# A change to a kernel

A Trainium2 kernel in Tile. Each change is traced through the code before it is run; then its result is given, and at the end why.

## The inputs

From the reference program:

~~~python
D_MODEL = 1024
BATCH = 1
SEQ = 512
DEPTH = 1
DEC_BATCH = 8
DEC_SEQ = 8
PAST_LEN = 4096
PAGE_SIZE = 128
CHUNK = 128
D_A = D_MODEL
A_GROUPS = 8
A_GROUP_DIM = D_A // A_GROUPS
EXPAND = 2
D_INNER = EXPAND * D_MODEL
SSD_HEAD_DIM = 64
SSD_HEADS = D_INNER // SSD_HEAD_DIM
SSD_GROUPS = 8
SSD_STATE = 128
CONV_W = 4
CONV_DIM = D_INNER + 2 * SSD_GROUPS * SSD_STATE
SSD_CHUNK = 128
N_MEM = 256
X_HEADS = 4
X_HEAD_DIM = 128
D_X = X_HEADS * X_HEAD_DIM
N_BRANCH = 3
EPS = 1e-6
IN_SIZES = (D_A, D_A, D_A, D_INNER, CONV_DIM, SSD_HEADS, D_X, D_X, N_BRANCH * D_MODEL)
IN_DIM = sum(IN_SIZES)
kernel_name = "hybrid_gmlp_ssd_memattn_step"
_first_inputs = setup_inputs
_narrow_inputs = setup_inputs
~~~

The reference program's inputs, by name, type and shape:

~~~text
x_prompt: float32 [1, 512, 1024]
x_sample: float32 [8, 8, 1024]
mem_prompt: float32 [1, 256, 1024]
cache_mem_k: float32 [1, 8, 256, 4, 128]
cache_mem_v: float32 [1, 8, 256, 4, 128]
state_ssm: float32 [1, 8, 32, 64, 128]
state_conv: float32 [1, 8, 3, 4096]
norm_g: float32 [1, 1024]
w_in: float32 [1, 1024, 13344]
conv_w: float32 [1, 4, 4096]
conv_b: float32 [1, 4096]
dt_bias: float32 [1, 32]
a_log: float32 [1, 32]
d_skip: float32 [1, 32]
ssd_norm_g: float32 [1, 2048]
ln_v_g: float32 [1, 1024]
ln_v_b: float32 [1, 1024]
w_spatial: float32 [1, 8, 128, 128]
b_spatial: float32 [1, 8, 128]
mem_norm_g: float32 [1, 1024]
w_mem_kv: float32 [1, 1024, 1024]
w_proj_a: float32 [1, 1024, 1024]
w_proj_b: float32 [1, 2048, 1024]
w_proj_x: float32 [1, 512, 1024]
w_out: float32 [1, 1024, 1024]
final_norm_g: float32 [1024]
~~~

## The kernel

This version passes the check below. Parts that the changes do not touch are left out, as marked.

~~~python
from contextlib import ExitStack
import concourse.bass as bass
import concourse.tile as tile
from concourse import mybir
from concourse.masks import make_identity
from concourse._compat import with_exitstack
F32 = mybir.dt.float32
F32R = mybir.dt.float32r
I32 = mybir.dt.int32
AF = mybir.ActivationFunctionType
ALU = mybir.AluOpType
AX = mybir.AxisListType
PSUM = bass.MemoryType.PSUM
DRAM = bass.MemoryType.DRAM
P = 128
D = 1024
KD = D // P
TP = 512
TS = 64
T = TP + TS
HT = T // 2
# ... lines 22 to 25 left out
G = 8
# ... lines 27 to 29 left out
RAWW = 608
TW = TP + 192
EPS = 1e-6
O_U, O_V, O_GA, O_Z, O_XBC, O_DT, O_Q, O_GX, O_M = 0, 1024, 2048, 3072, 5120, 9216, 9248, 9760, 10272
MEM = 256
XH = 4
DX = 512
@with_exitstack
def tile_hybrid_step(
    ctx: ExitStack,
    tc: tile.TileContext,
    x_prompt, x_sample, mem_prompt, cache_mem_k, cache_mem_v, state_ssm, state_conv, norm_g, w_in,
    conv_w, conv_b, dt_bias, a_log, d_skip, ssd_norm_g, ln_v_g, ln_v_b, w_spatial, b_spatial,
    mem_norm_g, w_mem_kv, w_proj_a, w_proj_b, w_proj_x, w_out, final_norm_g,
    y_prompt, y_sample, mk_out, mv_out, ssm_p, conv_p, ssm_s, conv_s, gv_out,
):
    nc = tc.nc
    V, S, PE, GP, SY = nc.vector, nc.scalar, nc.tensor, nc.gpsimd, nc.sync
    xp = x_prompt[0]
    xs_ = x_sample.rearrange("b t d -> (b t) d")
    w_in2 = w_in[0]
    cpool = ctx.enter_context(tc.tile_pool(name="const", bufs=1))
    rpool = ctx.enter_context(tc.tile_pool(name="w", bufs=2))
    hpool = ctx.enter_context(tc.tile_pool(name="hn", bufs=1))
    mpool = ctx.enter_context(tc.tile_pool(name="m", bufs=1))
# ... lines 55 to 60 stand in the diff
            bank[k] = stack.enter_context(tc.tile_pool(name=f"ps_{k}{y}", bufs=n, space=PSUM, reuse_waits="tile"))
    def acc_tile():
        return bank["acc"].tile([P, 512], F32, tag="acc", name="acc")
    def y_tile():
        return bank["yps"].tile([P, 512], F32, tag="yps", name="yps")
    def s_tile():
        return bank["sps"].tile([P, 512], F32, tag="sps", name="sps")
    ident = cpool.tile([P, P], F32, name="ident")
    make_identity(nc, ident)
    ones = cpool.tile([P, P], F32, name="ones")
    GP.memset(ones, 1.0)
    bm = cpool.tile([P, P], F32, name="bm")
    bm3 = bm.rearrange("p (b t) -> p b t", t=LS)
    GP.affine_select(out=bm3, in_=ones.rearrange("p (b t) -> p b t", t=LS), pattern=[[-LS, P // LS], [0, LS]],
                     compare_op=ALU.is_ge, fill=0.0, base=0, channel_multiplier=1)
    GP.affine_select(out=bm3, in_=bm3, pattern=[[LS, P // LS], [0, LS]],
                     compare_op=ALU.is_ge, fill=0.0, base=LS - 1, channel_multiplier=-1)
# ... lines 78 to 102 left out
    def load_block(src, r0, nk, cols):
        raw = rpool.tile([P, 2048], F32, tag="wraw", name="wraw").rearrange("p (k c) -> p k c", k=nk)
        o = 0
        for c0, n in cols:
            SY.dma_start(out=raw[:, :, o:o + n],
                         in_=src[r0:r0 + nk * P, c0:c0 + n].rearrange("(k p) c -> p k c", p=P))
            o += n
        return raw
    def wsplit(raw, nk, o, n=P, e=None):
        hi = ws["pool"].tile([P, 1024], F32R, tag="whi", name="whi")[:, 0:nk * n].rearrange("p (k c) -> p k c", k=nk)
        lo = ws["pool"].tile([P, 1024], F32R, tag="wlo", name="wlo")[:, 0:nk * n].rearrange("p (k c) -> p k c", k=nk)
        split(raw[:, :, o:o + n], hi, lo, e)
        return hi, lo
    def gemm(w, nk, xh, xl, n=P, width=HT, halves=2):
        hi, lo = w
        outs = []
        for f in range(halves):
            ps = acc_tile()
            sl = slice(f * width, (f + 1) * width)
# ... lines 122 to 126 left out
            for a, b in [p for t in terms for p in t]:
                PE.matmul(ps[:n, :width], lhsT=a, rhs=b[:, sl], start=(i == 0), stop=(i == last))
# ... lines 129 to 131 left out
    def gemm_half(w, nk, xh, xl, f):
        hi, lo = w
        ps = acc_tile()
        sl = slice(f * HT, (f + 1) * HT)
        n = 0
        for k in range(nk):
            for a, b in ((hi, xh), (hi, xl), (lo, xh)):
                PE.matmul(ps[:, 0:HT], lhsT=a[:, k], rhs=b(k)[:, sl], start=(n == 0), stop=(n == 3 * nk - 1))
                n += 1
        return ps[:, 0:HT], sl
# ... lines 142 to 144 left out
    def gate2(pool, ps, dst):
        for f in range(2):
            th = pool.tile([P, HT], F32, tag="th", name="th", bufs=2)
            S.activation(th, ps[f][:, 0:HT], AF.Tanh, scale=0.5)
            V.scalar_tensor_tensor(dst[:, f * HT:(f + 1) * HT], th, 1.0, ps[f][:, 0:HT], ALU.add, ALU.mult)
# ... lines 150 to 153 left out
    with ExitStack() as stb:
        banks(stb, 4, 1, 3)
        ws["pool"] = stb.enter_context(tc.tile_pool(name="wb", bufs=2))
        pb = stb.enter_context(tc.tile_pool(name="pb", bufs=1))
        xbuf = mpool.tile([P, KD * T], F32, tag="m", name="xbuf")
        grow = pb.tile([KD, P], F32, tag="xdd", name="grow", bufs=2)
        SY.dma_start(out=grow, in_=norm_g[0].rearrange("(q p) -> q p", p=P))
        xts = []
        def x_load(i):
            xt = xbuf[:, i * D:(i + 1) * D] if i < 4 else pb.tile([P, D], F32, tag="h0", name="xt4", bufs=2)
            if i < 4:
                SY.dma_start(out=xt, in_=xp[i * P:(i + 1) * P])
            else:
                SY.dma_start(out=xt[:TS], in_=xs_)
# ... lines 168 to 171 left out
        SY.dma_start(out=rawdt, in_=w_in2[:, O_DT:O_DT + H].rearrange("(k p) c -> p k c", p=P))
        x_load(3)
        x_load(4)
        wx0 = load_block(w_in2, 0, KD, [(O_XBC, 256)])
        junk = pb.tile([P, D], F32, tag="zs", name="junk", bufs=1)
# ... lines 177 to 181 left out
        for tiles in ((0, 1, 2), (3, 4)):
# ... lines 183 to 186 left out
            for a, i in enumerate(tiles):
                m = TS if i == 4 else P
                S.activation(junk[:m], xts[i][:m], AF.Square, accum_out=ss[:m, a:a + 1])
            q = rsqrt_(pb, ss[:, 0:n], 1.0 / D, EPS, "BT", root=True)
            for a, i in enumerate(tiles):
                m = TS if i == 4 else P
                V.tensor_scalar_mul(xts[i][:m], xts[i][:m], q[:m, a:a + 1])
            c0 = tiles[0] * P
            w = 3 * P if n == 3 else P + TS
            for k in range(KD):
                ps = s_tile()
                for a, i in enumerate(tiles):
                    m = TS if i == 4 else P
# ... lines 200 to 203 left out
        m_sb = mpool.tile([P, KD, T], F32, tag="m", name="m_sb")
# ... lines 205 to 210 left out
        S.activation(onesn, ones, AF.Copy, scale=1.0 / 1024.0)
        sel = pb.tile([P, 2, 3, 32], F32, tag="raw", name="sel", bufs=2)
# ... lines 213 to 218 left out
        SY.dma_start(out=vrow[0:16], in_=ssd_norm_g[0].rearrange("(q p) -> q p", p=P))
        SY.dma_start(out=vrow[16:48], in_=conv_b[0].rearrange("(q p) -> q p", p=P))
        cwrow = pb.tile([P, P], F32, tag="hT", name="cwrow", bufs=2)
        SY.dma_start(out=cwrow, in_=conv_w[0].rearrange("k (q p) -> (k q) p", p=P))
        dtb = pb.tile([H, 1], F32, name="dtb")
        SY.dma_start(out=dtb, in_=dt_bias[0].rearrange("(h o) -> h o", o=1))
        alog = pb.tile([P, H], F32, name="alog")
        SY.dma_start(out=alog, in_=a_log[0:1].to_broadcast([P, H]))
        dsk = pb.tile([P, H], F32, name="dsk")
        SY.dma_start(out=dsk, in_=d_skip[0:1].to_broadcast([P, H]))
# ... lines 229 to 241 left out
        wdt = wsplit(rawdt, KD, 0, H)
        ps = gemm(wdt, KD, xh, xl, n=H)
        dtF = pb.tile([H, TPAD], F32, tag="xs", name="dtF", bufs=2)
        V.memset(dtF[:, T:TPAD], 0.0)
        evac2(ps, lambda p, sl: S.activation(dtF[:, sl], p[:H], AF.Identity, bias=dtb[:, 0:1]))
# ... lines 247 to 250 left out
        dtr = pb.tile([P, HC], F32, tag="cacc", name="dtr", bufs=2)
        V.tensor_copy(dtr, tps[:, 0:HC])
        tmp = pb.tile([P, 3, HC], F32, tag="cacc", name="tmp", bufs=2)
        sa, sb, sc = tmp[:, 0], tmp[:, 1], tmp[:, 2]
        V.scalar_tensor_tensor(sa, dtr, -1.0, dtr, ALU.mult, ALU.max)
        S.activation(sa, sa, AF.Exp, scale=-1.0)
# ... lines 257 to 277 left out
        acs = pb.tile([P, HC], F32, tag="cacc", name="acs", bufs=2)
# ... lines 279 to 288 left out
        aF = pb.tile([H, TPAD], F32, tag="xs", name="aF", bufs=2)
        eF = pb.tile([H, TPAD], F32, tag="xs", name="eF", bufs=2)
# ... lines 291 to 296 left out
        a_scr = dpool.tile([H, T], F32, name="a_scr")
        e_scr = dpool.tile([H, T], F32, name="e_scr")
        SY.dma_start(out=a_scr, in_=aF[:, 0:T])
        SY.dma_start(out=e_scr, in_=eF[:, 0:T])
# ... lines 301 to 303 left out
        PE.matmul(rps[:, 64:128], lhsT=sel4, rhs=tri_bd[:, 0:TS], start=True, stop=True)
        w3 = pb.tile([96, 2, H], F32, name="w3")
        bm4 = pb.tile([96, 4], F32, name="bm4")
        tri4 = pb.tile([P, TS], F32, name="tri4")
# ... lines 308 to 319 left out
        for r in range(4):
            st = pb.tile([24, 1024], F32, tag="h0", name="st", bufs=2)
            SY.dma_start(out=st, in_=sconv[:, r * 1024:(r + 1) * 1024])
# ... lines 323 to 327 left out
        st_ = [dict() for _ in range(G)]
# ... lines 329 to 331 left out
        def conv_job(g, ci):
            d = st_[g]
            q = (2 * g, 2 * g + 1, 16 + g, 24 + g)[ci]
            k = {}
            def load():
                if ci == 0:
                    d["w"] = wx0 if g == 0 else load_block(w_in2, 0, KD, [(O_XBC + 256 * g, 256)])
                elif ci == 2:
                    d["w2"] = load_block(w_in2, 0, KD, [(O_XBC + 2048 + P * g, P), (O_XBC + 3072 + P * g, P)])
            def prep():
                k["w"] = wsplit(d["w" if ci < 2 else "w2"], KD, (ci % 2) * P)
            def half(f):
                ps, _ = gemm_half(k["w"], KD, xh, xl, f)
                if f == 0:
                    if ci == 0:
                        d["xs"] = pb.tile([P, 3, TW], F32, tag="xs", name="xs", bufs=2)
                        d["C"] = pb.tile([P, T], F32, tag="C", name="C", bufs=2)
                        d["cg"] = pb.tile([P, 4, 27], F32, tag="cg", name="cg", bufs=2)
                    raw = k["raw"] = pb.tile([P, RAWW], F32, tag="raw", name="raw", bufs=2)
                    smp = raw[:, 515:603].rearrange("p (b t) -> p b t", t=11)
                    GP.memset(raw[:, 0:3], 0.0)
                    GP.tensor_copy(smp[:, :, 0:3], csF[:, q].rearrange("p (b k) -> p b k", k=3))
                    S.copy(raw[:, 3:3 + HT], ps)
                    return
                raw = k["raw"]
                smp = raw[:, 515:603].rearrange("p (b t) -> p b t", t=11)
                S.copy(raw[:, 3 + HT:515], ps[:, 0:TP - HT])
                S.copy(smp[:, :, 3:11], ps[:, TP - HT:HT].rearrange("p (b t) -> p b t", t=LS))
                cg = d["cg"][:, ci]
                V.tensor_copy(cg[:, 0:3], raw[:, 512:515])
                V.tensor_copy(cg[:, 3:27].rearrange("p (b k) -> p b k", k=3), smp[:, :, 8:11])
                n = 600
                a = pb.tile([P, n], F32, tag="cacc", name="cacc", bufs=2)
                S.activation(a[:, 0:n], raw[:, 0:n], AF.Identity, scale=cwh[:, 0, q:q + 1], bias=cbh[:, q:q + 1])
                for i in range(1, 4):
                    V.scalar_tensor_tensor(a[:, 0:n], raw[:, i:i + n], cwh[:, i, q:q + 1], a[:, 0:n], ALU.mult, ALU.add)
                t_ = raw
                S.activation(t_[:, 0:n], a[:, 0:n], AF.Tanh)
                dst = d["C"] if ci == 3 else d["xs"][:, ci]
# ... lines 371 to 373 left out
                if ci == 3:
                    V.scalar_tensor_tensor(dst[:, TP:T].rearrange("p (b t) -> p b t", t=LS), t3, 1.0, a3, ALU.add, ALU.mult)
                else:
                    rows = dst[:, TP:TW].rearrange("p (f r t) -> p f r t", f=2, r=3)
# ... lines 378 to 382 left out
        def conv_out(g):
# ... lines 384 to 389 left out
            for ci, c0 in enumerate((256 * g, 256 * g + P, 2048 + P * g, 3072 + P * g)):
                S.dma_start(out=conv_p[0, 0, :, c0:c0 + P], in_=co[27 * ci:27 * ci + 3])
                S.dma_start(out=cso[:, c0:c0 + P], in_=co[27 * ci + 3:27 * ci + 27])
        def z_job(g, j):
            d = st_[g]
            k = {}
            def load():
                if j == 0:
                    d["wz"] = load_block(w_in2, 0, KD, [(O_Z + 256 * g, 256)])
            def prep():
                k["w"] = wsplit(d["wz"], KD, j * P)
            def half(f):
                if f == 0 and j == 0:
                    d["zs"] = pb.tile([P, 2, T], F32, tag="zs", name="zs", bufs=1)
                ps, sl = gemm_half(k["w"], KD, xh, xl, f)
                th = pb.tile([P, HT], F32, tag="th", name="th", bufs=2)
                S.activation(th, ps, AF.Tanh, scale=0.5)
                V.scalar_tensor_tensor(d["zs"][:, j, sl], th, 1.0, ps, ALU.add, ALU.mult)
            return Job(load, prep, half)
        def start_y(g):
            d = st_[g]
            d["ysb"] = pb.tile([P, 2, T], F32, tag="ysb", name="ysb", bufs=2)
            for j in range(2):
                dc = dcol[:, 2 * g + j:2 * g + j + 1]
                S.activation(d["ysb"][:, j, 0:TP], d["xs"][:, j, 0:TP], AF.Copy, scale=dc)
                S.activation(d["ysb"][:, j, TP:T].rearrange("p (f t) -> p f t", f=2),
                             d["xs"][:, j, TP:TW].rearrange("p (f r t) -> p f r t", f=2, r=3)[:, :, 0], AF.Copy, scale=dc)
            ebc = d["ebc"] = pb.tile([P, 2, T], F32, tag="ebc", name="ebc", bufs=1)
            es = e_scr[4 * g:4 * g + 4, :].rearrange("(j r) t -> r j t", r=2)
            for r in range(2):
                SY.dma_start(out=ebc[64 * r:64 * r + 64], in_=es[r][None].to_broadcast([64, 2, T]))
        def decays(g, c):
            d = st_[g]
            h0_ = 4 * g
            smp = c == 4
            w = TS if smp else P
            e = d["ex", c] = pb.tile([P, 4, P], F32, tag="e", name="e", bufs=3)
            ew = e[:, :, 0:w]
            SY.dma_start(out=ew, in_=a_scr[h0_:h0_ + 4, c * P:c * P + w][None].to_broadcast([P, 4, w]))
            V.tensor_tensor(ew, ew, (tri4 if smp else tri)[:, None, 0:w].to_broadcast([P, 4, w]), ALU.add)
            for h in range(4):
                S.activation(e[:, h, 0:w], e[:, h, 0:w], AF.Exp, bias=nacs[:, c, h0_ + h:h0_ + h + 1])
# ... lines 432 to 440 stand in the diff
                PE.transpose(tp[:, j * P:(j + 1) * P], xs[:, j, c0:c0 + P], ident)
            x4 = tp[:, 0:256].rearrange("p (h d) -> p h d", d=HD)
            xdt = d["xdt", c] = pb.tile([P, 4, HD], F32, tag="xdt", name="xdt", bufs=3)
            V.tensor_tensor(xdt, x4, dt[:, c, h0_:h0_ + 4, None].to_broadcast([P, 4, HD]), ALU.mult)
            if not smp:
                xdd = pb.tile([P, 4, HD], F32, tag="xdd", name="xdd", bufs=2)
                V.tensor_tensor(xdd, x4, wdec[:, c, h0_:h0_ + 4, None].to_broadcast([P, 4, HD]), ALU.mult)
# ... lines 448 to 454 stand in the diff
            xs = st_[g]["xs"]
            tp = s_tile()
            for k in range(3):
                PE.transpose(tp[:96, k * P:(k + 1) * P], xs[:, k, TP + 96:TP + 192], ident)
            stack(g, 1, tp)
        def chunk_cb(g, c):
            d = st_[g]
            xs, CF = d["xs"], d["C"]
            w = TS if c == 4 else P
            c0 = c * P
            e = d.pop(("ex", c))
            ew = e[:, :, 0:w]
            cb = s_tile()
            PE.matmul(cb[:, 0:w], lhsT=xs[:, 2, c0:c0 + P], rhs=CF[:, c0:c0 + w], start=True, stop=True)
            made = V.tensor_tensor(ew, ew, cb[:, None, 0:w].to_broadcast([P, 4, w]), ALU.mult)
            d["e", c] = e, d.pop(("xdt", c)), made
        def y_diag(g, cs):
            d = st_[g]
            yps = y_tile()
            w = TS if cs[0] == 4 else P
# ... lines 475 to 477 left out
            for i, (e, xdt, made) in enumerate(parts):
# ... lines 479 to 492 left out
        def state(g, c):
            d = st_[g]
            h0_ = 4 * g
            xdd, BT = d.pop(("xdd", c)), d.pop(("BT", c))
            sps = s_tile()
            PE.matmul(sps[:, 0:256], lhsT=BT, rhs=xdd.rearrange("p h d -> p (h d)"), start=True, stop=True)
            s4 = sps[:, 0:256].rearrange("p (h d) -> p h d", d=HD)
            hN = d["hT", c] = pb.tile([P, 4, HD], F32, tag="hT", name="hT", bufs=2)
            if c == 0:
                S.copy(hN, s4)
            else:
                V.tensor_tensor(hN, d["hT", c - 1], dec[:, c, h0_:h0_ + 4, None].to_broadcast([P, 4, HD]), ALU.mult)
                V.tensor_tensor(hN, hN, s4, ALU.add)
# ... lines 506 to 513 left out
        def y_off(g, c):
            d = st_[g]
            c0 = c * P
            hT, ysb = d["hT", c - 1], d["ysb"]
            yo = s_tile()
            for j in range(2):
                PE.matmul(yo[:, j * P:(j + 1) * P], lhsT=hT[:, 2 * j:2 * j + 2].rearrange("p h d -> p (h d)"),
                          rhs=d["C"][:, c0:c0 + P], start=True, stop=True)
            t1 = pb.tile([P, 2, P], F32, tag="t1", name="t1", bufs=2)
            V.tensor_tensor(t1, yo[:, 0:256].rearrange("p (j l) -> p j l", j=2), d["ebc"][:, :, c0:c0 + P], ALU.mult)
            ys = ysb[:, :, c0:c0 + P]
            V.tensor_tensor(ys, ys, t1, ALU.add)
        def y_smp(g):
            d = st_[g]
            ysb, yos = d["ysb"], d.pop("yos")
            tp = s_tile()
            for k in range(4):
                PE.transpose(tp[:, k * P:(k + 1) * P], yos[:, k * P:(k + 1) * P], ident)
            for j in range(2):
                yo = bass.AP(tensor=tp.tensor, offset=tp[:, 2 * j * P:2 * j * P + 1].offset,
                             ap=[tp.ap[0], [P, 2], [40, 4], [1, LS]])
                t1 = pb.tile([P, TS], F32, tag="t1", name="t1", bufs=2)
                V.tensor_tensor(t1.rearrange("p (f q l) -> p f q l", f=2, q=4), yo,
                                d["ebc"][:, j, TP:T].rearrange("p (f q l) -> p f q l", f=2, q=4), ALU.mult)
                ys = ysb[:, j, TP:T]
                V.tensor_tensor(ys, ys, t1, ALU.add)
# ... lines 540 to 556 left out
        def h0_load(g, j):
            hd = 4 * g + 2 * j
            h0 = st_[g]["h0", j] = pb.tile([P, NB, NS], F32, tag="h0", name="h0", bufs=2)
            SY.dma_start(out=h0, in_=state_ssm[0, :, hd:hd + 2].rearrange("b r d n -> (r d) b n"))
# ... lines 561 to 581 left out
        def c_h0(g, j):
            d = st_[g]
            CF = d["C"]
# ... lines 585 to 588 left out
            for f in range(2):
                for b in range(4):
                    m = PE.matmul(yo[32 * b:32 * b + 32, f * P:(f + 1) * P], lhsT=CF[:, TP + 32 * f:TP + 32 * f + 32],
# ... lines 592 to 595 left out
        def gate_y(g):
            d = st_[g]
            ysb, zs = d["ysb"], d["zs"]
            yf = ysb.rearrange("p j t -> p (j t)")
            V.tensor_tensor(yf, yf, zs.rearrange("p j t -> p (j t)"), ALU.mult)
            S.activation(zs.rearrange("p j t -> p (j t)"), yf, AF.Square)
            V.scalar_tensor_tensor(zs[:, 0], zs[:, 0], 8.0 * EPS, zs[:, 1], ALU.add, ALU.add)
            qq = pb.tile([P, 2, T], F32R, tag="qq", name="qq", bufs=1)
            split(zs[:, 0], qq[:, 0], qq[:, 1], V)
            d["qq"] = qq
        def norm_y(g):
            d = st_[g]
            ysb, qq = d["ysb"], d["qq"]
            rs = pb.tile([P, T], F32, tag="yos", name="rs", bufs=1)
            for f in range(2):
                sl = slice(f * HT, (f + 1) * HT)
                ms = acc_tile()
                PE.matmul(ms[:, 0:HT], lhsT=onesn, rhs=qq[:, 0, sl], start=True, stop=False)
                PE.matmul(ms[:, 0:HT], lhsT=onesn, rhs=qq[:, 1, sl], start=False, stop=True)
                S.activation(rs[:, sl], ms[:, 0:HT], AF.Ln)
            S.activation(rs, rs, AF.Exp, scale=-0.5)
            for j in range(2):
                q = 2 * g + j
                V.scalar_tensor_tensor(ysb[:, j], ysb[:, j], gh[:, q:q + 1], rs, ALU.mult, ALU.mult)
                t = pb.tile([P, 2, T], F32R, tag="hb", name="hb", bufs=4)
                split(ysb[:, j], t[:, 0], t[:, 1])
                hb[q] = t
        gate_th = {}
# ... lines 624 to 648 stand in the diff
            def load():
                if p % 2 == 0:
                    gate_th["p", r, p // 2] = load_block(w_proj_b[0], r * 512, 4, [(p * 256, 512)])
            def prep():
                k["w"] = wsplit(gate_th["p", r, p // 2], 4, (p % 2) * 256, 256)
            def half(j):
                jj = 2 * p + j
                w = [t[:, :, j * P:(j + 1) * P] for t in k["w"]]
                for f in range(2):
                    ps, sl = gemm_half(w, 4, lambda i: hb[4 * r + i][:, 0], lambda i: hb[4 * r + i][:, 1], f)
                    dst = m_sb[:, jj, sl]
                    if r == 0:
                        S.copy(dst, ps)
                    else:
                        V.tensor_tensor(dst, dst, ps, ALU.add)
                if r == 3:
                    S.dma_start(out=m_scr[:, jj], in_=m_sb[:, jj])
# ... lines 666 to 696 stand in the diff
                w[9] = [lambda: yd(g, 4), lambda: h0_T(g, 0, 1), lambda: h0_new(g, 0, 0), lambda: h0_new(g, 0, 1)]
                w[10] = [lambda: c_h0(g, 0), lambda: h0_T(g, 1, 0), lambda: h0_T(g, 1, 1)]
                w[11] = [lambda: h0_new(g, 1, 0), lambda: h0_new(g, 1, 1), lambda: c_h0(g, 1)]
                return w
            halves = [(j, h) for j in (conv_job(0, ci) for ci in range(4)) for h in range(2)]
            between = {}
# ... lines 703 to 710 stand in the diff
                n = len(halves) - u0
                if g == 0:
                    put(u0 + 2, lambda: chunk_a(0, 0), lambda: conv_out(0))
                else:
                    between[u0 - 1] = between.get(u0 - 1, []) + [lambda g=g: chunk_a(g, 0)]
                w = steps(g)
                at = PLACES.get(g, (0, 1, 2, 4, 5, 7, 8, 9, 10, 12, 13, 14))
                for i, a in enumerate(at):
                    put(u0 + a, *w[i])
                if g + 1 < G:
                    put(u0 + n - 3, lambda g=g: decays(g + 1, 0), lambda g=g: decays(g + 1, 1))
                    put(u0 + n + (3 if g < 2 else -1), lambda g=g: conv_out(g + 1))
# ... lines 723 to 730 stand in the diff
            at = {id(j): i for i, j in enumerate(jobs)}
            jobs[0].load()
            jobs[0].prep()
            jobs[1].load()
            for j, h in units:
                if j is None:
                    for w_ in h:
                        w_()
                    continue
                i = at[id(j)]
                if h == 0:
                    if i + 2 < len(jobs):
                        jobs[i + 2].load()
                    if i + 1 < len(jobs):
                        jobs[i + 1].prep()
                j.half(h)
    lo_last[0] = True
# ... lines 748 to 755 left out
    def token_sums():
        F = mpool.tile([P, 4, 4 * HT], F32, tag="m", name="F")
        for i, (k0, h) in enumerate(((0, 0), (0, 1), (4, 1), (4, 0))):
# ... lines 759 to 776 left out
    def wino_w(raw):
        f0, f1 = raw[:, :, 0:P], raw[:, :, P:256]
# ... lines 779 to 784 left out
        for names, src in ((("A11", "A12"), f0), (("S2", "S3"), s[:, 0:2].rearrange("p a k c -> p (a k) c")),
# ... lines 786 to 792 left out
            for i, n in enumerate(names):
# ... lines 794 to 802 left out
    def wino(raw, X):
        w = wino_w(raw)
        a, b, c = acc_tile(), acc_tile(), acc_tile()
        p1, u2, p7 = (pS["pool"].tile([P, HT], F32, tag=t, name=t, bufs=1) for t in ("p1", "u2", "p7"))
        wino_mm(a, w["A11"], X_["B11"], True)
        S.copy(p1, a[:, 0:HT])
        wino_mm(b, w["A12"], X_["B21"], True)
        V.tensor_tensor(X[:, 0, A_], b[:, 0:HT], p1, ALU.add)
        wino_mm(a, w["S2"], X_["T2"], False)
        S.copy(u2, a[:, 0:HT])
        wino_mm(c, w["S3"], X_["T3"], True)
        S.copy(p7, c[:, 0:HT])
        wino_mm(a, w["S1"], X_["T1"], False)
        V.tensor_tensor(X[:, 1, B_], a[:, 0:HT], p7, ALU.add)
        wino_mm(c, w["A22"], X_["T4"], False)
        V.tensor_tensor(X[:, 1, A_], c[:, 0:HT], u2, ALU.add)
        wino_mm(a, w["S4"], X_["B22"], False)
        S.copy(X[:, 0, B_], a[:, 0:HT])
        return X
    def flat(X):
        return X.rearrange("p j t -> p (j t)")
    def wino_gate2(raw, X):
        wino(raw, X)
        for j in range(2):
            th = pS["pool"].tile([P, T], F32, tag="th", name="th", bufs=2)
            S.activation(th, X[:, j], AF.Tanh, scale=0.5)
            V.scalar_tensor_tensor(X[:, j], th, 1.0, X[:, j], ALU.add, ALU.mult)
        return X
    def wino_th(raw, X):
        wino(raw, X)
        S.activation(flat(X), flat(X), AF.Tanh, scale=0.5)
        return X
    def in_block(c0):
        return load_block(w_in2, 0, KD, [(c0, 256)])
    k_scr = dpool.tile([P, 2, DX], F32, name="k_scr")
    v_scr = dpool.tile([P, 2, DX], F32, name="v_scr")
    m2_scr = dpool.tile([P, KD, T], F32, name="m2_scr")
    with ExitStack() as sta:
# ... lines 841 to 848 left out
        def kp_slot(src, key, c0, kp, e=None):
            if kp % 2 == 0:
                raws[key, kp // 2] = load_block(src, kp // 2 * 512, 4, [(c0, 512)])
# ... lines 852 to 855 left out
        hs = pW.tile([P, KD, TS], F32, tag="w1", name="hs", bufs=1)
        V.tensor_tensor(hs, hn_hi[:, :, TP:T], hn_lo[:, :, TP:T], ALU.add)
        wsp = cut(ha_tile("wsp", F32)).rearrange("p (g s) -> p g s", g=G)
        SY.dma_start(out=wsp, in_=w_spatial[0].rearrange("g t s -> t g s"))
        bsp = pv.tile([P, G, P], F32, name="bsp")
        SY.dma_start(out=bsp, in_=b_spatial[0][None].to_broadcast([P, G, P]))
        GP.affine_select(out=wsp, in_=wsp, pattern=[[0, G], [-1, P]], compare_op=ALU.is_ge, fill=0.0,
                         base=0, channel_multiplier=1)
        wT = pv.tile([P, G, P], F32, name="wT")
        lrow = pv.tile([16, P], F32, name="lrow")
        SY.dma_start(out=lrow[0:8], in_=ln_v_g[0].rearrange("(q p) -> q p", p=P))
        SY.dma_start(out=lrow[8:16], in_=ln_v_b[0].rearrange("(q p) -> q p", p=P))
        lcol = pv.tile([P, 16], F32, name="lcol")
        wbd = pv.tile([TS, G, NB, LS], F32, name="wbd")
        def spatial_weights():
# ... lines 871 to 887 left out
            PE.matmul(ps[:TS, 0:TS], lhsT=rep.rearrange("p b t -> p (b t)"), rhs=wT[0:LS, :, 0:LS], start=True, stop=True)
            V.tensor_tensor(wbd, ps[:TS, 0:TS].rearrange("p (g t) -> p g t", t=LS)[:, :, None, :].to_broadcast([TS, G, NB, LS]),
                            bm3[0:TS, None, 0:NB, :].to_broadcast([TS, G, NB, LS]), ALU.mult)
        vT = pv.tile([P, 5, D], F32, name="vT")
        bst = pv.tile([P, 5, 4, 6], F32, name="bst")
        vs = {}
        def v_block(B):
            pss = [acc_tile() for _ in range(4)]
            vs[B] = y_tile()
            for kp in range(4):
                if kp == 2:
                    v_sample(B, 0)
                w = kp_slot(w_in2, ("v", B), O_V + 512 * B, kp)
                for i in range(4):
                    c = slice(i * P, (i + 1) * P)
                    for k2 in range(2):
                        k = 2 * kp + k2
                        for q, (x, r) in enumerate(((xh, 0), (xl, 0), (xh, 1))):
# ... lines 906 to 910 left out
        def v_sample(B, q):
# ... lines 912 to 918 left out
            for a in range(2):
                b = 2 * B + a
                S.activation(vT[:TS, 4, b * 256:(b + 1) * 256], ps[64 * a:64 * a + 64, 0:256], AF.Gelu)
                V.bn_stats(bst[:TS, 4, b], vT[:TS, 4, b * 256:(b + 1) * 256])
# ... lines 923 to 925 left out
        def mem_load():
            SY.dma_start(out=mgb, in_=mem_norm_g[0:1].to_broadcast([P, D]))
            for i in range(2):
                xt = cut(ha_tile("mx", F32))
                SY.dma_start(out=xt, in_=mem_prompt[0, i * P:(i + 1) * P])
                mxs.append(xt)
        def mem_norm():
# ... lines 933 to 935 left out
            mr = rsqrt_(pv, mss, 1.0 / D, EPS)
# ... lines 937 to 951 left out
        def kv_block(B, scr, dst):
            pss = [acc_tile() for _ in range(2)]
            for kp in range(4):
                w = kp_slot(w_mem_kv[0], ("kv", B), 512 * B, kp)
                for i in range(2):
                    for k2 in range(2):
                        k = 2 * kp + k2
                        x = [meT[k // 4, r][:, k % 4, i * P:(i + 1) * P] for r in range(2)]
                        for q, (xr, r) in enumerate(((0, 0), (1, 0), (0, 1))):
                            PE.matmul(pss[i], lhsT=x[xr], rhs=w[:, r, k2], start=(k + q == 0), stop=(k == KD - 1 and q == 2))
            o = cut(ha_tile("kvo", F32)).rearrange("p (i c) -> p i c", i=2)
            for i in range(2):
                S.copy(o[:, i], pss[i])
            S.dma_start(out=scr, in_=o)
            S.dma_start(out=dst[0, 0].rearrange("(i p) h d -> p i (h d)", p=P), in_=o)
        def v_norm():
            lg = pW.tile([TS, 2, 1024], F32, tag="w2", name="lg", bufs=4)
            SY.dma_start(out=lg[:, 0], in_=ln_v_g[0:1].to_broadcast([TS, D]))
            SY.dma_start(out=lg[:, 1], in_=ln_v_b[0:1].to_broadcast([TS, D]))
            mv = pv.tile([P, 5, 2], F32, name="mv")
            V.memset(mv[TS:P, 4], 1.0)
            for i in range(5):
                n = TS if i == 4 else P
# ... lines 975 to 978 left out
            for i in range(5):
                n = TS if i == 4 else P
                S.activation(vT[:n, i], vT[:n, i], AF.Identity, scale=r[:n, i:i + 1], bias=nm[:n, i:i + 1])
            V.tensor_tensor(lg[:, 0], vT[:TS, 4], lg[:, 0], ALU.mult)
# ... lines 983 to 985 left out
        def tile_gemm(raw, j, xh, xl):
            t = w_slot().rearrange("p r (k c) -> p r k c", k=KD)
            split(raw[:, :, j * P:(j + 1) * P], t[:, 0], t[:, 1])
            return gemm((t[:, 0], t[:, 1]), KD, xh, xl)
        def spatial(j):
            sp = y_tile()
            for i in range(4):
                PE.matmul(sp[:, i * P:(i + 1) * P], lhsT=vT[:, i, j * P:(j + 1) * P], rhs=wT[:, j], start=True, stop=True)
            sq = s_tile()
            PE.matmul(sq[:, 0:TS], lhsT=vT[:TS, 4, j * P:(j + 1) * P], rhs=wbd[:, j].rearrange("p b t -> p (b t)"),
                      start=True, stop=True)
            g = lcol[:, j:j + 1]
            V.scalar_tensor_tensor(SP[:, j, 0:TP].rearrange("p (c t) -> p c t", t=P), sp.rearrange("p (c t) -> p c t", t=P), g,
                                   bsp[:, j, None, :].to_broadcast([P, 4, P]), ALU.mult, ALU.add)
            V.scalar_tensor_tensor(SP[:, j, TP:T].rearrange("p (b t) -> p b t", t=LS), sq[:, 0:TS].rearrange("p (b t) -> p b t", t=LS),
                                   g, bsp[:, j, None, 0:LS].to_broadcast([P, NB, LS]), ALU.mult, ALU.add)
        mem_load()
        v_block(0)
        v_sample(0, 1)
        F = token_sums()
        mem_norm()
        spatial_weights()
        mem_T()
        v_block(1)
        v_sample(1, 1)
        token_splits(F, (1, 2, 3, 0))
        v_norm()
        kv_block(0, k_scr, mk_out)
        SP = mpool.tile([P, KD, T], F32, tag="m", name="SP")
        for j in range(KD):
            spatial(j)
        stv.close()
        pS["pool"] = pool_(st_t, "pS", "left")
# ... lines 1019 to 1042 stand in the diff
                ps = tile_gemm(raw, j, lambda k: ha[k // 2][0][:, k % 2], lambda k: ha[k // 2][1][:, k % 2])
                def put(q, sl):
                    V.scalar_tensor_tensor(th[:, j, sl], th[:, j, sl], 1.0, q, ALU.add, ALU.mult)
                evac2(ps, put)
                V.tensor_tensor(m_sb[:, 2 * p + j], m_sb[:, 2 * p + j], th[:, j], ALU.add)
            S.dma_start(out=m2_scr[:, 2 * p:2 * p + 2], in_=m_sb[:, 2 * p:2 * p + 2])
# ... lines 1049 to 1057 stand in the diff
            prev = cur
    SCALE = float(P) ** -0.5
    phx = pool_(st_x, "phx", "right")
    def hx_tile(name, dt=F32R):
        return phx.tile([P, 2, T], dt, tag="hx", name=name, bufs=4)
    hx = []
    with ExitStack() as stq:
        pxx = pool_(stq, "pxx", "right")
        kF = pxx.tile([P, XH, MEM], F32, name="kF")
        vN = pxx.tile([P, 2, DX], F32, name="vN")
        def keys():
            kN = pxx.tile([P, 2, DX], F32, tag="pT", name="kN", bufs=1)
            SY.dma_start(out=kN, in_=k_scr)
            SY.dma_start(out=vN, in_=v_scr)
            for q in range(2):
                tp = s_tile()
                for h in range(2):
                    for i in range(2):
# ... lines 1076 to 1089 left out
        def attend(h, qF, gx):
            cv = pxx.tile([P, 2 * NB, P], F32, tag="cv", name="cv", bufs=1)
            SY.dma_start(out=cv, in_=cache_mem_v[0, :, :, h].rearrange("b (i p) d -> p (b i) d", p=P))
            cks = []
            for b in range(0, NB, 2):
                ck = pxx.tile([P, 4, P], F32, tag="ck", name="ck", bufs=3)
                SY.dma_start(out=ck, in_=cache_mem_k[0, b:b + 2, :, h].rearrange("b (i p) d -> p (b i) d", p=P))
# ... lines 1097 to 1157 left out
        thx = mpool.tile([P, KD, T], F32, tag="m", name="thx")
        def gate_x(p):
            wino_th(in_block(O_M + 2 * D + 256 * p), thx[:, 2 * p:2 * p + 2])
        q01 = wino(in_block(O_Q), hx_tile("q", F32))
        g01 = wino_gate2(in_block(O_GX), hx_tile("gx", F32))
        keys()
        q23 = wino(in_block(O_Q + 256), thx[:, 4:6])
        attend(0, q01[:, 0], g01[:, 0])
        g23 = wino_gate2(in_block(O_GX + 256), thx[:, 6:8])
# ... lines 1167 to 1172 left out
    m_sb = pe.tile([P, KD, T], F32, name="m3")
    for p in range(4):
        SY.dma_start(out=m_sb[:, 2 * p:2 * p + 2], in_=m2_scr[:, 2 * p:2 * p + 2])
    fgs = pe.tile([P, 512], F32, name="fgs")
    xsm = pe.tile([P, 512], F32, name="xsm")
    for a in range(2):
        r, c = slice(64 * a, 64 * a + 64), slice(512 * a, 512 * a + 512)
        SY.dma_start(out=fgs[r], in_=final_norm_g.rearrange("(o d) -> o d", o=1)[:, c].to_broadcast([TS, 512]))
        SY.dma_start(out=xsm[r], in_=xs_[:, c])
    wx = {}
    def wx_load(q):
        raw = load_block(w_proj_x[0], 0, XH, [(q * 512, 512)])
        for j in range(4):
            t = wx[4 * q + j] = pe.tile([P, 2, XH, P], F32R, tag="wx", name="wx", bufs=4)
            split(raw[:, :, j * P:(j + 1) * P], t[:, 0], t[:, 1])
# ... lines 1188 to 1192 left out
    fg = po.tile([P, D], F32, name="fg")
    SY.dma_start(out=fg, in_=final_norm_g.rearrange("(o d) -> o d", o=1).to_broadcast([P, D]))
    wo_raw, wo = {}, {}
    so = y_tile()
    def wo_load(q):
        raw = wo_raw[q] = load_block(w_out[0], 2 * q * P, 2, [(0, D)])
        hl = [po.tile([P, 2, D], F32R, name=f"wo{r}{q}") for r in range(2)]
        for a in range(2):
            split(raw[:, a], hl[0][:, a], hl[1][:, a])
        wo[q] = hl
    merged = {}
    def sample_out(q):
        first = None
        for k in (q, q + 1):
            for a in range(2):
                m = PE.matmul(so[64 * a:64 * a + 64, :], lhsT=m_sb[:, k, TP:T], rhs=wo_raw[k // 2][:, k % 2, 512 * a:512 * a + 512],
# ... lines 1209 to 1211 left out
    for jj in range(KD):
        if jj == 4:
            wx_load(1)
        t = wx.pop(jj)
        pss = gemm((t[:, 0], t[:, 1]), XH, lambda k: hx[k][:, 0], lambda k: hx[k][:, 1])
        def put(q, sl):
            V.scalar_tensor_tensor(thx[:, jj, sl], thx[:, jj, sl], 1.0, q, ALU.add, ALU.mult)
        evac2(pss, put)
        merged[jj] = V.tensor_tensor(m_sb[:, jj], m_sb[:, jj], thx[:, jj], ALU.add)
        split(m_sb[:, jj], hn_hi[:, jj], hn_lo[:, jj])
        if jj % 2 == 0:
            wo_load(jj // 2)
        if jj > 0 and jj % 2 == 0:
            sample_out(jj - 2)
    sample_out(KD - 2)
    def rms(ss):
        return rsqrt_(po, ss, 1.0 / D, EPS, root=True)
# ... lines 1229 to 1232 left out
    S.activation(junk(512), xsm, AF.Square, accum_out=sq[:, 0:1])
# ... lines 1234 to 1238 left out
        S.dma_start(out=y_sample.rearrange("b t d -> (b t) d")[:, 512 * a:512 * a + 512], in_=xsm[64 * a:64 * a + 64])
    for i in range(4):
        c = slice(i * P, (i + 1) * P)
        xt = po.tile([P, D], F32, tag="xt", name="xt", bufs=2)
        SY.dma_start(out=xt, in_=xp[c])
# ... lines 1244 to 1246 left out
        for p_, (c0, cn) in enumerate(pieces):
            ps = acc_tile()
            for k in range(KD):
                hi, lo = (wo[k // 2][r][:, k % 2, c0:c0 + cn] for r in range(2))
                for q, (x, w) in enumerate(((xh, hi), (xl, hi), (xh, lo))):
# ... lines 1252 to 1262 left out
        if last:
            S.activation(xt[:, 0:512], xt[:, 0:512], AF.Copy, scale=r)
            S.dma_start(out=y_prompt[0, c, 0:512], in_=xt[:, 0:512])
            V.scalar_tensor_tensor(xt[:, 512:D], xt[:, 512:D], r, fg[:, 512:D], ALU.mult, ALU.mult)
            SY.dma_start(out=y_prompt[0, c, 512:D], in_=xt[:, 512:D])
        else:
            V.scalar_tensor_tensor(xt, xt, r, fg, ALU.mult, ALU.mult)
            SY.dma_start(out=y_prompt[0, c], in_=xt)
# ... lines 1271 to 1276 left out
def kernel(**inputs):
# ... lines 1278 to 1288 left out
    for i, (shape, dtype) in enumerate(_OUTS):
# ... lines 1290 to 1294 left out
    got = tuple(r.results[0][f"out_{i}_dram"] for i in range(len(_OUTS)))
    return got
~~~

## The check

Each version is built for the chip and then run in the instruction-level simulator with its race detector on. The run must end, and the outputs must be finite and agree with the reference within bounds. A version can fail by a data race, a semaphore race, a deadlock, NaN or inf, wrong values, a read of memory that it has not written, or a refusal by the build. The simulator fills memory that was never written with NaN and refuses most reads of bytes that still belong to an earlier tile. Tile gives a tile its slot at its first write; tiles of one tag take their slots in the order in which the code first writes them, while other ready work may be reordered; a deadlock over slots is found when the kernel is built. The race detector takes semaphore waits and drains, with what follows from them, as order. Queue order serves between TensorE's matmuls and transposes, except in the row-tile case below; on another engine it does not order a compute instruction's write after an earlier compute instruction's read, whatever the distance. It also counts as data races, when nothing orders them, two engines on one PSUM bank and 32-partition quadrant, reads included; two matmuls from different row tiles of one tiling mode into one bank and quadrant; and two Pool instructions in which different Q7 cores both read or both write the same 16 partitions, the cores being counted from each operand's start partition. A wait on an engine's compute instruction covers its earlier compute instructions. Most reads of SBUF or PSUM bytes last written under another tensor's name are refused, padding included.

## Change 1, to the kernel above

~~~diff
--- before.py
+++ after.py
@@ -55,6 +55,7 @@
     dpool = ctx.enter_context(tc.tile_pool(name="scr", bufs=1, space=DRAM))
     m_scr = dpool.tile([P, KD, T], F32, name="m_scr")
     g_scr = dpool.tile([P, KD, T], F32, name="g_scr")
+    mb_scr = dpool.tile([P, KD, T], F32, name="mb_scr")
     bank = {}
     def banks(stack, acc, y, s):
         for k, n in (("acc", acc), ("yps", y), ("sps", s)):
@@ -432,9 +433,8 @@
         def chunk_a(g, c):
             d = st_[g]
             h0_ = 4 * g
-            xs, CF = d["xs"], d["C"]
+            xs = d["xs"]
             smp = c == 4
-            w = TS if smp else P
             c0 = c * P
             tp = s_tile()
             for j in range(3):
@@ -448,7 +448,6 @@
                 BT = pb.tile([P, P], F32, tag="BT", name="BT", bufs=2)
                 S.copy(BT, tp[:, 256:384])
                 d["xdd", c], d["BT", c] = xdd, BT
-                chunk_cb(g, c)
             else:
                 stack(g, 0, tp)
         def chunk_t4(g):
@@ -624,25 +623,15 @@
         def gate_job(jj):
             k = {}
             def load():
-                if jj % 2 == 0:
-                    gate_th["w", jj // 2] = load_block(w_in2, 0, KD, [(O_GA + jj * P, 256)])
+                k["raw"] = load_block(w_in2, 0, KD, [(O_GA + jj * P, P)])
             def prep():
-                k["w"] = wsplit(gate_th["w", jj // 2], KD, (jj % 2) * P)
+                k["w"] = wsplit(k["raw"], KD, 0)
             def half(f):
-                if f == 0:
-                    if jj < 3:
-                        if jj == 0:
-                            gate_th["x"] = pb.tile([P, 3, TW], F32, tag="xs", name="thx", bufs=2)
-                        gate_th[jj] = gate_th["x"][:, jj, 0:T]
-                    else:
-                        tag, nb = (("raw", 2), ("raw", 2), ("cacc", 2), ("cacc", 2), ("C", 2))[jj - 3]
-                        gate_th[jj] = pb.tile([P, T], F32, tag=tag, name="thm", bufs=nb)
                 ps, sl = gemm_half(k["w"], KD, xh, xl, f)
                 th = pb.tile([P, HT], F32, tag="th", name="th", bufs=2)
                 S.activation(th, ps, AF.Tanh, scale=0.5)
-                V.scalar_tensor_tensor(gate_th[jj][:, sl], th, 1.0, ps, ALU.add, ALU.mult)
-                if f == 1:
-                    S.dma_start(out=g_scr[:, jj], in_=gate_th[jj])
+                V.scalar_tensor_tensor(th, th, 1.0, ps, ALU.add, ALU.mult)
+                S.dma_start(out=g_scr[:, jj, sl], in_=th)
             return Job(load, prep, half)
         def proj_job(r, p):
             k = {}
@@ -666,31 +655,33 @@
             return Job(load, prep, half)
         with tc.manual_schedule(engines={mybir.EngineType.PE}):
             def group_jobs(g):
-                c = [conv_job(g + 1, ci) for ci in range(4)] if g + 1 < G else [gate_job(0), gate_job(1), gate_job(2), gate_job(3)]
+                c = [conv_job(g + 1, ci) for ci in range(4)] if g + 1 < G else [gate_job(3), gate_job(4)]
                 z = [z_job(g, 0), z_job(g, 1)]
                 if g == 0:
-                    return [z[0], *c, z[1]]
+                    return [z[0], c[0], c[1], gate_job(0), c[2], c[3], z[1]]
                 if g == 1:
-                    return [c[0], c[1], z[0], c[2], c[3], z[1]]
+                    return [c[0], gate_job(1), c[1], z[0], c[2], gate_job(2), c[3], z[1]]
                 if g == 2:
                     return [c[0], c[1], z[0], z[1], c[2], proj_job(0, 0), c[3], proj_job(0, 1)]
                 p = [proj_job(g // 2 - 1, 2 * (g % 2) + i) for i in range(2)]
                 a, b = (p, z) if g % 2 else (z, p)
+                if g == G - 1:
+                    return [c[0], a[0], c[1], a[1], b[0], b[1]]
                 return [c[0], a[0], c[1], a[1], c[2], b[0], c[3], b[1]]
             def yd(g, *cs):
                 y_add(g, cs, y_diag(g, cs))
             def steps(g):
                 w = [[] for _ in range(12)]
-                w[0] = [lambda: start_y(g), lambda: decays(g, 2), lambda: chunk_a(g, 1)]
-                w[1] = [lambda: state(g, 0)]
+                w[0] = [lambda: chunk_cb(g, 0), lambda: start_y(g), lambda: decays(g, 2), lambda: chunk_a(g, 1)]
+                w[1] = [lambda: chunk_cb(g, 1), lambda: state(g, 0)]
                 if g > 0:
                     w[1] += [lambda: y_smp(g - 1), lambda: gate_y(g - 1)]
                 w[2] = [lambda: state(g, 1), lambda: chunk_a(g, 2)]
-                w[3] = [lambda: y_off(g, 1), lambda: yd(g, 0, 1), lambda: decays(g, 3)]
+                w[3] = [lambda: chunk_cb(g, 2), lambda: y_off(g, 1), lambda: yd(g, 0, 1), lambda: decays(g, 3)]
                 if g > 0:
                     w[3] += [lambda: norm_y(g - 1)]
                 w[4] = [lambda: state(g, 2), lambda: chunk_a(g, 3), lambda: decays(g, 4)]
-                w[5] = [lambda: y_off(g, 2), lambda: chunk_a(g, 4), lambda: h0_load(g, 0)]
+                w[5] = [lambda: chunk_cb(g, 3), lambda: y_off(g, 2), lambda: chunk_a(g, 4), lambda: h0_load(g, 0)]
                 w[6] = [lambda: state(g, 3), lambda: chunk_t4(g), lambda: h0_load(g, 1)]
                 w[7] = [lambda: y_off(g, 3), lambda: chunk_cb(g, 4)]
                 w[8] = [lambda: yd(g, 2, 3), lambda: state_out(g), lambda: h0_T(g, 0, 0)]
@@ -703,8 +694,8 @@
             def put(u, *fs):
                 between.setdefault(u, []).extend(fs)
             put(7, lambda: decays(0, 0), lambda: decays(0, 1))
-            PLACES = {0: (3, 4, 5, 6, 7, 8, 9, 10, 11, 12, 13, 14), 1: (1, 3, 4, 5, 6, 7, 8, 9, 10, 12, 13, 14),
-                      2: (1, 3, 4, 5, 6, 7, 8, 9, 10, 11, 12, 13)}
+            PLACES = {0: (3, 4, 5, 6, 7, 8, 9, 10, 11, 12, 13, 14), 1: (1, 2, 3, 5, 6, 7, 9, 10, 11, 12, 13, 14),
+                      G - 1: tuple(range(12))}
             for g in range(G):
                 u0 = len(halves)
                 halves += [(j, h) for j in group_jobs(g) for h in range(2)]
@@ -723,8 +714,8 @@
             units = []
             for u, x in enumerate(halves):
                 units += [x, (None, between.get(u, []))]
-            tail = {0: [lambda: y_smp(G - 1), lambda: gate_y(G - 1)], 5: [lambda: norm_y(G - 1)]}
-            for i, u in enumerate([(j, h) for j in (gate_job(jj) for jj in range(4, 8)) for h in range(2)]):
+            tail = {0: [lambda: y_smp(G - 1), lambda: gate_y(G - 1)], 3: [lambda: norm_y(G - 1)]}
+            for i, u in enumerate([(j, h) for j in (gate_job(jj) for jj in range(5, 8)) for h in range(2)]):
                 units += [u, (None, tail.get(i, []))]
             units += [(j, h) for j in (proj_job(3, p) for p in range(4)) for h in range(2)]
             jobs = [u[0] for u in units if u[0] is not None and u[1] == 0]
@@ -1019,24 +1010,30 @@
         pu = pool_(sta, "pu", "right")
         def u_tile(tag):
             return pu.tile([P, 2, T], F32, tag=tag, name=tag, bufs=2)
-        for p in range(4):
+        kv_block(1, v_scr, mv_out)
+        def u_pair(p):
             G_ = u_tile("g")
             SY.dma_start(out=G_, in_=g_scr[:, 2 * p:2 * p + 2])
+            U = wino(in_block(O_U + 256 * p), u_tile("u"))
             sp = flat(SP[:, 2 * p:2 * p + 2])
             V.scalar_tensor_tensor(sp, sp, 0.5, flat(G_), ALU.mult, ALU.mult)
-        kv_block(1, v_scr, mv_out)
-        def u_pair(p):
-            U = wino(in_block(O_U + 256 * p), u_tile("u"))
             S.activation(flat(U), flat(U), AF.Gelu)
-            V.tensor_tensor(flat(U), flat(U), flat(SP[:, 2 * p:2 * p + 2]), ALU.mult)
+            V.tensor_tensor(flat(U), flat(U), sp, ALU.mult)
             hi, lo = ha_tile("ha"), ha_tile("ha")
             split(flat(U), flat(hi), flat(lo))
             ha.append((hi, lo))
+        def gate_b(p):
+            mp = u_tile("g")
+            SY.dma_start(out=mp, in_=m_scr[:, 2 * p:2 * p + 2])
+            thb = wino_th(in_block(O_M + D + 256 * p), u_tile("u"))
+            V.scalar_tensor_tensor(flat(mp), flat(thb), 1.0, flat(mp), ALU.add, ALU.mult)
+            S.dma_start(out=mb_scr[:, 2 * p:2 * p + 2], in_=mp)
         for p in range(4):
             u_pair(p)
+            gate_b(p)
         m_sb = mpool.tile([P, KD, T], F32, tag="m", name="m_sb")
         for p in range(4):
-            SY.dma_start(out=m_sb[:, 2 * p:2 * p + 2], in_=m_scr[:, 2 * p:2 * p + 2])
+            SY.dma_start(out=m_sb[:, 2 * p:2 * p + 2], in_=mb_scr[:, 2 * p:2 * p + 2])
         def proj_a(p, th):
             raw = load_block(w_proj_a[0], 0, KD, [(256 * p, 256)])
             for j in range(2):
@@ -1049,9 +1046,6 @@
         prev = None
         for p in range(5):
             if p < 4:
-                thb = flat(wino_th(in_block(O_M + D + 256 * p), u_tile("u")))
-                m2 = flat(m_sb[:, 2 * p:2 * p + 2])
-                V.scalar_tensor_tensor(m2, thb, 1.0, m2, ALU.add, ALU.mult)
                 cur = p, wino_th(in_block(O_M + 256 * p), u_tile("g"))
             if prev is not None:
                 proj_a(*prev)
~~~

### Trace

1. The diff in order.
 - `mb_scr`: a new DRAM tile `[P, KD, T]`.
 - `chunk_a`: loses `CF`, `w` and its call of `chunk_cb(g, c)`.
 - `gate_job`: each job now loads its own 128 columns (tag `wraw`), computes in `th` (tag `th`, bufs=2) and stores a half to `g_scr[:, jj, sl]`. The holders in tags `xs`, `raw`, `cacc` and `C` go.
 - `group_jobs`: gate 0 enters group 0, gates 1 and 2 group 1, gates 3 and 4 group 7.
 - `steps`: gains explicit `chunk_cb(g, 0..3)` calls. `PLACES` gets new positions.
 - The tail runs gates 5 to 7, with `norm_y` at unit 3.
 - Later phase: `kv_block(1, ...)` moves up, `u_pair` takes in the SP product, and `gate_b` (tags `g`, `u`) writes `mb_scr`, from which `m_sb` is loaded. The loop over `proj_a` loses its `thb` block.

2. `mb_scr`. Each `gate_b(p)` for p = 0..3 stores pair `2p:2p+2`, and the later loop loads the same pairs under the same name. All eight indices are covered, and the RAW on the DRAM tile is tracked. Writer before reader: closed.

3. `g_scr` coverage. Gates 0; 1, 2; 3, 4; 5, 6, 7 make eight jj values, with two halves each at `sl = f*HT`. With HT = 288, the columns are 0..287 and 288..575, which is T = 576. `SY.dma_start(out=G_, in_=g_scr[:, 2 * p:2 * p + 2])` reads only written bytes. In `gate_job`, the in-place `V.scalar_tensor_tensor(th, th, 1.0, ps, ...)` has one SBUF tensor and one PSUM input, which VectorE may take. `th` is HT wide and so is the DRAM slice. Closed.

4. `chunk_cb` against `chunk_a`. `chunk_cb` pops `("ex", c)`, set by `decays(g, c)`, and `("xdt", c)`, set by `chunk_a(g, c)`. For c = 0: decays and `chunk_a(g, 0)` come before w[0]. For c = 1: `chunk_a(g, 1)` in w[0], cb in w[1]. For c = 2: `chunk_a` in w[2], cb in w[3], before `yd(g, 0, 1)`, which needs only 0 and 1. For c = 3: w[4], then w[5]. For c = 4: w[5], then w[7] as before. Each key exists before its pop. Tag `e` has three buffers; decays(3) is in w[3] after `yd(g, 0, 1)`, while 0, 1, 2 were live. No key fault here.

5. The raw weight slots. The lines are `rpool = ctx.enter_context(tc.tile_pool(name="w", bufs=2))` and `raw = rpool.tile([P, 2048], F32, tag="wraw", name="wraw")`, without a `bufs` argument. So two blocks can be live at once. A block lives until its last split:
 - conv `"w"`: loaded for ci 0, last read by the prep of ci 1;
 - conv `"w2"`: loaded for ci 2, last read by the prep of ci 3;
 - `"wz"`: loaded for z 0, last read by the prep of z 1;
 - a gate block: loaded and read by one job.
 The driver, at half 0 of job i, calls `jobs[i + 2].load()` and then `jobs[i + 1].prep()`. Does any order of jobs require three live blocks?

6. Group 0: `z0, c0, c1, gate0, c2, c3, z1`. `wz` holds one slot from the start to the prep of z1. The other slot serves `w` (free after the prep of c1), then gate 0's block (free after its prep), then `w2` (free after the prep of c3). Each next prep in that list depends only on blocks whose predecessors are already split. Next, group 1's c0 block takes the slot that `w2` leaves. Peak demand is two, so this order closes.

7. Group 1: `c0, gate1, c1, z0, c2, gate2, c3, z1`, numbered 0 to 7.
 - `w` takes one slot and gate 1's block the other. Gate 1's prep, at job 0, frees its slot.
 - At job 1, `z0.load()` puts `wz` in that slot; `c1.prep()` frees `w`.
 - At job 2, `c2.load()` puts `w2` in the slot that `w` left; `z0.prep()` reads `wz`, which z1 still needs.
 - At job 3, `gate2.load()` makes a third block. Slots: `wz` (last reader z1's prep, issued at job 6) and `w2` (last reader c3's prep, issued at job 5). Neither is free. `c2.prep()` reads `w2` but does not release it.
 - At job 4, `gate2.prep()` splits the third block into new `whi` and `wlo` tiles.
 - At job 5, `c3.prep()` splits `w2`; at job 6, `z1.prep()` splits `wz`.

8. Can c3's prep run ahead of gate 2's to free `w2`? The split engines are not under `manual_schedule`, which names only PE, so ready work there may be reordered. But `wsplit` allocates `ws["pool"].tile(..., tag="whi")` and `tag="wlo"`, and tiles of one tag get first writes in code order. Gate 2's `whi` comes before c3's and z1's. So c3's split must follow gate 2's first write; that write needs gate 2's DMA; that DMA needs a `wraw` slot; and the slots come free only by c3's or z1's splits. The cycle is: gate 2 raw → slot of `w2` or `wz` → split of c3 or z1 → `whi` of gate 2 → gate 2 raw. The body of `split` is left out, but its call has `raw` as source and `hi`, `lo` as outputs, which is all the cycle needs.

9. Was the old order free of this? The old group 1, `c0, c1, z0, c2, c3, z1`, had `wz` and `w2` live with nothing loaded and split between c2 and c3. The inserted `gate_job(2)` between c2 and c3, while `wz` spans to z1, is the new third claimant.

10. The other orders. Group 2 runs z0 and z1 side by side before c2, then `w2` with one proj block: two. Groups 3 to 6 interleave two pairs at a time: two. Group 7, `gate3, p0, gate4, p1, z0, z1`, has the proj block plus one gate block, then `wz`: two. The tail's gates are single blocks. Only group 1 exceeds the slots.

11. Later phase. `u_tile("g")` and `u_tile("u")` have two buffers each; `G_`, `U`, `mp` and `thb` are used up within their own function calls. `flat(mp)` with `flat(thb)` are two SBUF operands starting at partition 0. `SP` is written by `spatial(j)` before this block. No earlier fault appears here.

12. Weighing. The cycle over the two `wraw` slots in group 1 depends on code order and buffer counts, not on timing, so it stands on every schedule. A deadlock over slots is found at the build, before any value or race can be seen. The forecast is a deadlock, with gate 2's weight block waiting for a slot that only later splits can release.

Verdict before the run: it deadlocks (chance of passing: 4 in 100).

### Result

The version deadlocked.

~~~text
DeadlockException: Deadlock detected!
Tile h0_2873 (needed by I-2874, InstDMACopy from kernel.py::559) is waiting for a slot of tag 'h0' (without tag= or offset=, a tile's tag is its name) of pool 'pb' (bufs=2); all of that tag's slots are held by h0_2002, h0_2097.
Tile wraw_1889 (needed by I-1890, InstDMACopy from kernel.py::108) is waiting for a slot of tag 'wraw' (without tag= or offset=, a tile's tag is its name) of pool 'w' (bufs=2); all of that tag's slots are held by wraw_1656, wraw_1771.
Tile ebc_2473 (needed by I-2474, InstDMACopy from kernel.py::421) is waiting for a slot of tag 'ebc' (without tag= or offset=, a tile's tag is its name) of pool 'pb' (bufs=1); all of that tag's slots are held by ebc_1636.
Tile e_2318 (needed by I-2319, InstDMACopy from kernel.py::429) is waiting for a slot of tag 'e' (without tag= or offset=, a tile's tag is its name) of pool 'pb' (bufs=3); all of that tag's slots are held by e_1639, e_1864, e_1939.
Tile raw_2584 (needed by I-2585, InstMemset from kernel.py::353) is waiting for a slot of tag 'raw' (without tag= or offset=, a tile's tag is its name) of pool 'pb' (bufs=2); all of that tag's slots are held by raw_2224, raw_2461.
If the tiles on a line above must be live at the same time, raise bufs= for their tag or give some of them another tag.
  line 1286, in kernel: with _tile.TileContext(nc) as tc:
~~~

## Trying a fix

Steps 7 and 8 found it. `wraw_1889` is gate 2's block; holders `wraw_1656` and `wraw_1771` are group 1's `wz` and `w2`. The `ebc`, `e`, `raw` and `h0` lines follow from the stall. A repair must split gate 2's block before both others are live.

~~~diff
--- before.py
+++ after.py
@@ -661,5 +661,5 @@
                     return [z[0], c[0], c[1], gate_job(0), c[2], c[3], z[1]]
                 if g == 1:
-                    return [c[0], gate_job(1), c[1], z[0], c[2], gate_job(2), c[3], z[1]]
+                    return [c[0], gate_job(1), c[1], gate_job(2), z[0], c[2], c[3], z[1]]
                 if g == 2:
                     return [c[0], c[1], z[0], z[1], c[2], proj_job(0, 0), c[3], proj_job(0, 1)]
~~~

Gate 2's block now takes the slot that gate 1's or c1's split frees, and is itself split before z0 and c2 need their pair; between c2 and c3 nothing else is loaded and split. Group 1 keeps sixteen units, so `PLACES` still fits; c3 and z1 stay put, while z0 and c2 come one job later, still after `gate_y(0)`. The remaining risk is a race or another slot fault, in the new step order or the later phase, which the deadlock hid. Chance of passing: 84 in 100.

The patched version passed the check.

The run confirms that moving `gate_job(2)` ahead of `z[0]` cures the slot fault; group 0's order, also in that build, needed no mending. The patched version was not run on a chip. It adds no ordering device and gives up only gate 2's place between c2 and c3. "A repair must split gate 2's block before both others are live" is too strong: by the slot count, a place after c3 or z1 would also serve.

## Why change 1 failed

The deciding rule has two parts. The kernel's `bufs=2` on pool `w` lets two `wraw` blocks live at once, and by the check's text tiles of one tag are first written in code order, so a later split cannot take its `whi` and `wlo` ahead of gate 2's. Before the change, c2 and c3 were neighbours in group 1, so no third block had to be split while `wz` and `w2` were both held.

On a chip. The build stops while the instructions are being ordered, so no program exists and nothing reaches a chip.

The trace in hindsight. The forecast of a deadlock was right. Steps 7 and 8 decided it and hold: three blocks over two slots, then the `whi`/`wlo` order that stops c3's or z1's split from going first. Step 8 needed only the call of `split`, whose body is left out, as it said. The failing build already bears out step 6, since both holders are group 1's blocks and so group 0's had given up their slots. Step 10's clearance of the later groups could not be seen in that build, which stopped first; the patched version leaves those orders as they were and passes. It also keeps the `chunk_cb` moves, `g_scr` halves, `mb_scr` and `gate_b` of steps 2 to 4 and 11.

To carry over. When a job with its own weight block is inserted into a job list or moved in it, count the blocks live from each load to its last split against the tag's slots, and check whether code-order first writes of the split outputs let a later split go first.
